# Extending the seven-product block scheme: a fifth pair in the gate projections, the output projection as two quads, and the re-timed setup, bank and slot use around them

A Trainium2 kernel in Tile, reviewed for correctness before it was run.

## The reference

~~~python
import jax, jax.numpy as jnp
from jax import lax
import numpy as np
D_MODEL = 2048
BATCH = 1
SEQ = 256
DEPTH = 1
N_ATT_HEADS = 8
HEAD_DIM = 128
ATT_WIDTH = N_ATT_HEADS * HEAD_DIM
MOBA_BLOCK = 256
MOBA_TOPK = 3
Q_CHUNK = 128
N_SGU_GROUPS = 8
SGU_GROUP_DIM = 128
SGU_WIDTH = N_SGU_GROUPS * SGU_GROUP_DIM
SGU_CHUNK = 128
IN_SPLITS = (ATT_WIDTH, ATT_WIDTH, ATT_WIDTH, ATT_WIDTH,
             SGU_WIDTH, SGU_WIDTH, SGU_WIDTH,
             D_MODEL, D_MODEL)
IN_WIDTH = 4 * ATT_WIDTH + 3 * SGU_WIDTH + 2 * D_MODEL
EPS = 1e-6
NEG_INF = -1e30
kernel_name = "hybrid_moba_gmlp_gated_layer"
def rms_norm(x, g):
    xf = x.astype(jnp.float32)
    y = xf * lax.rsqrt(jnp.mean(xf * xf, axis=-1, keepdims=True) + EPS)
    return (y * g.astype(jnp.float32)).astype(x.dtype)
def moba_attention(q, k, v):
    B, S, H, Dh = q.shape
    nb = -(-S // MOBA_BLOCK)
    s_pad = nb * MOBA_BLOCK
    topk = min(MOBA_TOPK, nb)
    nc = S // Q_CHUNK
    scale = Dh ** -0.5
    qh = q.transpose(0, 2, 1, 3)
    pad = ((0, 0), (0, 0), (0, s_pad - S), (0, 0))
    kh = jnp.pad(k.transpose(0, 2, 1, 3), pad)
    vh = jnp.pad(v.transpose(0, 2, 1, 3), pad)
    k_blocks = kh.reshape(B, H, nb, MOBA_BLOCK, Dh)
    v_blocks = vh.reshape(B, H, nb, MOBA_BLOCK, Dh)
    k_mean = jnp.mean(k_blocks.astype(jnp.float32), axis=3)
    q_chunks = qh.reshape(B, H, nc, Q_CHUNK, Dh).transpose(2, 0, 1, 3, 4)
    bi = jnp.arange(B)[:, None, None, None]
    hi = jnp.arange(H)[None, :, None, None]
    blk_ids = jnp.arange(nb)
    def one_chunk(args):
        qc, c = args
        q_pos = c * Q_CHUNK + jnp.arange(Q_CHUNK)
        cur = (c * Q_CHUNK) // MOBA_BLOCK
        gate = jnp.einsum('bhqd,bhnd->bhqn', qc.astype(jnp.float32), k_mean)
        gate = jnp.where(blk_ids < cur, gate, NEG_INF)
        _, idx = lax.top_k(gate, topk)
        valid = idx < cur
        k_sel = k_blocks[bi, hi, idx]
        v_sel = v_blocks[bi, hi, idx]
        s_past = jnp.einsum('bhqd,bhqknd->bhqkn', qc, k_sel,
                            preferred_element_type=jnp.float32) * scale
        s_past = jnp.where(valid[..., None], s_past, NEG_INF)
        k_own = lax.dynamic_index_in_dim(k_blocks, cur, axis=2, keepdims=False)
        v_own = lax.dynamic_index_in_dim(v_blocks, cur, axis=2, keepdims=False)
        s_own = jnp.einsum('bhqd,bhnd->bhqn', qc, k_own,
                           preferred_element_type=jnp.float32) * scale
        key_pos = cur * MOBA_BLOCK + jnp.arange(MOBA_BLOCK)
        s_own = jnp.where(key_pos[None, :] <= q_pos[:, None], s_own, NEG_INF)
        logits = jnp.concatenate(
            [s_past.reshape(B, H, Q_CHUNK, topk * MOBA_BLOCK), s_own], axis=-1)
        p = jax.nn.softmax(logits, axis=-1)
        p_past = p[..., :topk * MOBA_BLOCK].reshape(B, H, Q_CHUNK, topk, MOBA_BLOCK)
        p_own = p[..., topk * MOBA_BLOCK:]
        o = (jnp.einsum('bhqkn,bhqknd->bhqd', p_past.astype(v_sel.dtype), v_sel)
             + jnp.einsum('bhqn,bhnd->bhqd', p_own.astype(v_own.dtype), v_own))
        return o.astype(qc.dtype)
    out = lax.map(one_chunk, (q_chunks, jnp.arange(nc, dtype=jnp.int32)))
    return out.transpose(1, 0, 3, 2, 4).reshape(B, S, H * Dh)
def spatial_gating(u, v, v_norm_g, w_s, b_s):
    B, S, _ = u.shape
    n = S // SGU_CHUNK
    vg = rms_norm(v.reshape(B, S, N_SGU_GROUPS, SGU_GROUP_DIM), v_norm_g)
    vg = vg.reshape(B, n, SGU_CHUNK, N_SGU_GROUPS, SGU_GROUP_DIM)
    causal = jnp.tril(jnp.ones((SGU_CHUNK, SGU_CHUNK), dtype=bool))
    w = jnp.where(causal[None], w_s, jnp.zeros((), w_s.dtype))
    mixed = jnp.einsum('gts,bnsgc->bntgc', w, vg) + b_s.T[:, :, None]
    return u * mixed.reshape(B, S, SGU_WIDTH)
def hybrid_layer(x, norm_g, w_in, q_norm_g, k_norm_g, sgu_norm_g, w_s, b_s,
                 w_proj_a, w_proj_b, w_out):
    B, S, _ = x.shape
    h = rms_norm(x, norm_g)
    proj = h @ w_in
    cuts = [int(c) for c in np.cumsum(IN_SPLITS)[:-1]]
    q, k, v, z_a, u_b, v_b, z_b, g_a, g_b = jnp.split(proj, cuts, axis=-1)
    q = rms_norm(q.reshape(B, S, N_ATT_HEADS, HEAD_DIM), q_norm_g)
    k = rms_norm(k.reshape(B, S, N_ATT_HEADS, HEAD_DIM), k_norm_g)
    v = v.reshape(B, S, N_ATT_HEADS, HEAD_DIM)
    att = moba_attention(q, k, v)
    y_a = (att * jax.nn.silu(z_a)) @ w_proj_a
    sgu = spatial_gating(jax.nn.gelu(u_b), jax.nn.gelu(v_b), sgu_norm_g, w_s, b_s)
    y_b = (sgu * jax.nn.silu(z_b)) @ w_proj_b
    merged = jax.nn.sigmoid(g_a) * y_a + jax.nn.sigmoid(g_b) * y_b
    return x + merged @ w_out
def setup_inputs(seed: int = 0) -> dict:
    key = jax.random.key(seed)
    ks = jax.random.split(key, 12)
    f32 = jnp.float32
    x = jax.random.normal(ks[0], (BATCH, SEQ, D_MODEL), f32)
    norm_g = 1.0 + 0.02 * jax.random.normal(ks[1], (DEPTH, D_MODEL), f32)
    w_in = jax.random.normal(ks[2], (DEPTH, D_MODEL, IN_WIDTH), f32) * D_MODEL ** -0.5
    q_norm_g = 1.0 + 0.02 * jax.random.normal(ks[3], (DEPTH, HEAD_DIM), f32)
    k_norm_g = 1.0 + 0.02 * jax.random.normal(ks[4], (DEPTH, HEAD_DIM), f32)
    sgu_norm_g = 1.0 + 0.02 * jax.random.normal(ks[5], (DEPTH, SGU_GROUP_DIM), f32)
    w_spatial = jax.random.normal(ks[6], (DEPTH, N_SGU_GROUPS, SGU_CHUNK, SGU_CHUNK), f32) * SGU_CHUNK ** -0.5
    b_spatial = 1.0 + 0.1 * jax.random.normal(ks[7], (DEPTH, N_SGU_GROUPS, SGU_CHUNK), f32)
    w_proj_a = jax.random.normal(ks[8], (DEPTH, ATT_WIDTH, D_MODEL), f32) * ATT_WIDTH ** -0.5
    w_proj_b = jax.random.normal(ks[9], (DEPTH, SGU_WIDTH, D_MODEL), f32) * SGU_WIDTH ** -0.5
    w_out = jax.random.normal(ks[10], (DEPTH, D_MODEL, D_MODEL), f32) * D_MODEL ** -0.5
    return {"x": x, "norm_g": norm_g, "w_in": w_in, "q_norm_g": q_norm_g,
            "k_norm_g": k_norm_g, "sgu_norm_g": sgu_norm_g, "w_spatial": w_spatial,
            "b_spatial": b_spatial, "w_proj_a": w_proj_a, "w_proj_b": w_proj_b,
            "w_out": w_out}
def reference(x, norm_g, w_in, q_norm_g, k_norm_g, sgu_norm_g, w_spatial, b_spatial,
              w_proj_a, w_proj_b, w_out):
    for l in range(DEPTH):
        x = hybrid_layer(x, norm_g[l], w_in[l], q_norm_g[l], k_norm_g[l], sgu_norm_g[l],
                         w_spatial[l], b_spatial[l], w_proj_a[l], w_proj_b[l], w_out[l])
    return x
_drawn_inputs = setup_inputs
def setup_inputs(seed=0):
    import zlib
    import numpy as np
    out = dict(_drawn_inputs(seed))
    spreads = {}
    factors = {'norm_g': 6.342, 'q_norm_g': 8.0, 'k_norm_g': 8.0, 'sgu_norm_g': 8.0, 'b_spatial': 2.845}
    for name, (base, spread) in spreads.items():
        noise = np.random.default_rng([zlib.crc32(name.encode()), seed]).standard_normal(out[name].shape)
        drawn = base * np.exp(spread * noise) if base else spread * noise
        out[name] = __import__('jax').numpy.asarray(drawn.astype(out[name].dtype))
    for name, factor in factors.items():
        out[name] = (out[name] * factor).astype(out[name].dtype)
    return out
~~~

## The kernel before

This version passed the check below.

~~~python
from contextlib import ExitStack
import numpy as np
import concourse.bacc as bacc
import concourse.bass as bass
import concourse.tile as tile
from concourse import mybir
from concourse.bass_utils import run_bass_kernel_spmd
from concourse.masks import make_identity
from concourse._compat import with_exitstack
F32 = mybir.dt.float32
F32R = mybir.dt.float32r
BF16 = mybir.dt.bfloat16
U8 = mybir.dt.uint8
AF = mybir.ActivationFunctionType
ALU = mybir.AluOpType
AX = mybir.AxisListType
P = 128
S = 256
D = 2048
KT = D // P
H = 8
EPS = 1e-6
NEG_INF = -1e30
ATT_SCALE = P ** -0.5
WORDS = 2048
B = 512
COLS = {"q": 0, "k": 1024, "v": 2048, "za": 3072, "ub": 4096, "vb": 5120, "zb": 6144,
        "ga": 7168, "gb": 9216}
SK = (0, 1, 2, 3)
MIXED = (4, 5, 0, 1, 6, 2, 3, 7)
PLAIN = (0, 1, 2, 3, 4, 5, 6, 7)
NVEC = KT + 2 + H
def schedule():
    s = []
    def quad(name, c, order):
        s.extend(("quad", name, c, kp, n) for n, kp in enumerate(order))
    quad("q", 0, PLAIN)
    for name in ("k", "v", "za", "vb", "ub", "zb"):
        quad(name, 0, MIXED)
    for c in range(4):
        quad("g", c, MIXED)
        s.extend(("proj", "proj", c, q, q) for q in range(4))
    for c in range(4):
        s.extend(("out", "out", c, q, q) for q in range(4))
    return s
@with_exitstack
def hybrid_layer_kernel(
    ctx: ExitStack,
    tc: tile.TileContext,
    w: bass.AP,
    xT: bass.AP,
    x: bass.AP,
    wsT: bass.AP,
    sg: bass.AP,
    out: bass.AP,
):
    nc = tc.nc
    G = schedule()
    NG = len(G)
    const = ctx.enter_context(tc.tile_pool(name="const", bufs=1))
    big = ctx.enter_context(tc.tile_pool(name="big", bufs=10))
    unit = ctx.enter_context(tc.tile_pool(name="unit", bufs=10))
    wpool = ctx.enter_context(tc.tile_pool(name="wpool", bufs=6))
    small = ctx.enter_context(tc.tile_pool(name="small", bufs=4))
    psum = ctx.enter_context(tc.tile_pool(name="psum", bufs=1, space=bass.MemoryType.PSUM))
    def slot(dtype, name):
        return big.tile([P, WORDS], dtype, tag="big", name=name)
    def u(name, dtype=F32):
        return unit.tile([P, B], dtype, tag="u", name=name)
    def bank(b, name):
        return psum.tile([P, B], F32, tag=f"b{b}", name=name)
    def f(ap):
        return ap.bitcast(F32)
    raw, wh, wl, th, tl = {}, {}, {}, {}, {}
    def strassen(i):
        return i < NG and G[i][0] == "quad" and G[i][1] != G[0][1] and G[i][3] in SK
    def load_piece(i, a, b):
        nc.sync.dma_start(raw[i][:, a:b], w[i, :, a:b])
    def new_raw(i):
        raw[i] = wpool.tile([P, WORDS], F32, tag="raw", bufs=4, name=f"raw{i}")
    def load(i, pieces=1):
        if i >= NG:
            return
        new_raw(i)
        n = WORDS // pieces
        for a in range(pieces):
            load_piece(i, a * n, (a + 1) * n)
    def halve(h, l, r):
        nc.scalar.copy(h, r)
        nc.vector.tensor_tensor(l, r, f(h), op=ALU.subtract)
    def split(i, pieces=1, js=None):
        if i >= NG:
            return
        r = raw[i]
        if not strassen(i):
            if i not in wh:
                wh[i] = wpool.tile([P, WORDS], F32R, tag="wh", bufs=3, name=f"wh{i}")
                wl[i] = wpool.tile([P, WORDS], F32R, tag="wl", bufs=3, name=f"wl{i}")
            n = WORDS // pieces
            for j in js or range(pieces):
                sl = slice(j * n, (j + 1) * n)
                halve(wh[i][:, sl], wl[i][:, sl], r[:, sl])
            return
        t = wpool.tile([P, WORDS], F32, tag="raw", bufs=4, name=f"t{i}")
        two = t[:, 0:2 * B].rearrange("p (a n) -> p a n", a=2)
        nc.vector.tensor_tensor(two, r[:, B:3 * B].rearrange("p (a n) -> p a n", a=2),
                                r[:, None, 0:B].to_broadcast([P, 2, B]), op=ALU.add)
        nc.vector.tensor_tensor(t[:, 2 * B:3 * B], t[:, 0:B], r[:, 2 * B:3 * B], op=ALU.add)
        nc.vector.tensor_tensor(t[:, 3 * B:], t[:, 2 * B:3 * B], r[:, 3 * B:], op=ALU.add)
        wh[i] = wpool.tile([P, 3 * B], F32R, tag="whp", bufs=2, name=f"whp{i}")
        wl[i] = wpool.tile([P, 3 * B], F32R, tag="wlp", bufs=2, name=f"wlp{i}")
        halve(wh[i], wl[i], r[:, B:])
        th[i] = wpool.tile([P, WORDS], F32R, tag="wh", bufs=3, name=f"th{i}")
        tl[i] = wpool.tile([P, WORDS], F32R, tag="wl", bufs=3, name=f"tl{i}")
        halve(th[i], tl[i], t)
    X = {}
    def heads(ap):
        return ap.rearrange("p (h d) -> p h d", d=P)
    xv = const.tile([P, NVEC + S], F32, name="xv")
    vec = xv[:, 0:NVEC]
    xt = [slot(F32, f"xt{i}").rearrange("p (k t) -> p k t", t=S) for i in range(2)]
    xu_h, xu_l = [], []
    def load_x(p0, p1):
        nc.sync.dma_start(xt[p0 // 8][:, p0 % 8:(p1 - 1) % 8 + 1, :],
                          xT[:, NVEC + p0 * S:NVEC + p1 * S].rearrange("p (k t) -> p k t", t=S))
    new_raw(0)
    nc.sync.dma_start(xv, xT[:, 0:NVEC + S])
    load_piece(0, 0, B)
    load_piece(0, B, 2 * B)
    load_x(1, 2)
    load_piece(0, 2 * B, WORDS)
    load_x(2, 4)
    load(1, pieces=2)
    load_x(4, 8)
    load(2, pieces=2)
    load_x(8, 12)
    load(3)
    load_x(12, 16)
    xn = [slot(F32, f"xnat{m}") for m in range(2)]
    for m in range(2):
        nc.sync.dma_start(xn[m], x[m * P:(m + 1) * P, :])
    for i in range(2):
        xu_h.append(slot(F32R, f"xuh{i}").rearrange("p (k t) -> p k t", t=S))
        xu_l.append(slot(F32R, f"xul{i}").rearrange("p (k t) -> p k t", t=S))
    warm = unit.tile([P, B], BF16, tag="u", name="warm")
    nc.vector.memset(warm, 0.0)
    ps_w = bank(0, "ps_w")
    for _ in range(8):
        nc.tensor.matmul(ps_w, warm[:, 0:P], warm, start=True, stop=True)
    def split_x(kp, js=None):
        i, a = kp // 4, 2 * (kp % 4)
        for j in js or range(2):
            src = xv[:, NVEC:] if kp + j == 0 else xt[i][:, a + j, :]
            nc.scalar.activation(xt[i][:, a + j, :], src, AF.Copy, scale=vec[:, 2 * kp + j:2 * kp + j + 1])
        sl = slice(a + js[0], a + js[0] + 1) if js else slice(a, a + 2)
        src = xt[i][:, sl, :]
        nc.scalar.copy(xu_h[i][:, sl, :], src)
        nc.vector.tensor_tensor(xu_l[i][:, sl, :], src, f(xu_h[i][:, sl, :]), op=ALU.subtract)
    ident = const.tile([P, P], F32, name="ident")
    make_identity(nc, ident)
    mhalf = const.tile([P, 8], F32, name="mhalf")
    nc.gpsimd.memset(mhalf, -0.5)
    tri_f = u("tri_f").rearrange("p (h t) -> p h t", t=P)
    nc.gpsimd.memset(tri_f, 1.0)
    nc.gpsimd.affine_select(out=tri_f, in_=tri_f, pattern=[[0, 4], [-1, P]], base=0,
                            channel_multiplier=1, compare_op=ALU.is_ge, fill=0.0)
    tri = const.tile([P, 4, P], U8, name="tri")
    nc.gpsimd.tensor_copy(tri, tri_f)
    gain = const.tile([P, P], F32, name="gain")
    def load_mix():
        X["ws"] = [u(f"ws{c}") for c in range(2)]
        for c in range(2):
            t = heads(X["ws"][c])
            nc.sync.dma_start(t, wsT[:, 4 * c:4 * c + 4, :])
            nc.gpsimd.affine_select(out=t, in_=t, pattern=[[0, 4], [1, P]], base=0,
                                    channel_multiplier=-1, compare_op=ALU.is_ge, fill=0.0)
        nc.sync.dma_start(gain, bass.AP(tensor=sg.tensor, offset=sg.offset, ap=[[0, P], [1, P]]))
    rstd = const.tile([P, 2], F32, name="rstd")
    R = xv[:, NVEC:]
    ssum = const.tile([P, 2], F32, name="ssum")
    def rsqrt(dst, src, n, count):
        ms = small.tile([P, 8], F32, tag="ms", name="ms")
        nc.vector.tensor_scalar(ms[:, :n], src, 1.0 / count, EPS, op0=ALU.mult, op1=ALU.add)
        nc.gpsimd.tensor_tensor(dst, ms[:, :n], mhalf[:, :n], op=ALU.pow)
    def stats():
        for m in range(2):
            nc.scalar.activation(xn[m], xn[m], AF.Square, accum_out=ssum[:, m:m + 1])
        rsqrt(rstd, ssum, 2, D)
    def stats_row():
        ps = bank(0, "ps_R")
        for m in range(2):
            nc.tensor.transpose(ps[:, m * P:(m + 1) * P], rstd[:, m:m + 1].to_broadcast([P, P]), ident)
        nc.scalar.copy(R, ps[:, 0:S])
    xh, xl = [None, None], [None, None]
    Fs, Fh, Fl = None, None, None
    def normalise(i):
        src = xt[i]
        nc.vector.tensor_tensor(src, src, R[:, None, :].to_broadcast([P, 8, S]), op=ALU.mult)
    def halves_x(i):
        xh[i] = slot(F32R, f"xh{i}").rearrange("p (k t) -> p k t", t=S)
        xl[i] = slot(F32R, f"xl{i}").rearrange("p (k t) -> p k t", t=S)
        nc.scalar.copy(xh[i], xt[i])
        nc.vector.tensor_tensor(xl[i], xt[i], f(xh[i]), op=ALU.subtract)
    def forms():
        nonlocal Fs
        Fs = slot(F32, "F").rearrange("p (a k t) -> p a k t", a=4, t=P)
        X = xt[0].rearrange("p (k h) t -> p k h t", h=2)
        a11, a12, a21, a22 = X[:, :, 0, 0:P], X[:, :, 1, 0:P], X[:, :, 0, P:], X[:, :, 1, P:]
        F = [Fs[:, a] for a in range(4)]
        nc.vector.tensor_tensor(F[0], a22, a21, op=ALU.subtract)
        nc.vector.scalar_tensor_tensor(F[1], F[0], -1.0, a11, op0=ALU.mult, op1=ALU.subtract)
        nc.vector.tensor_tensor(F[2], a11, a21, op=ALU.subtract)
        nc.vector.tensor_tensor(F[3], a12, F[1], op=ALU.add)
    def halves_f():
        nonlocal Fh, Fl
        Fh = slot(F32R, "Fh").rearrange("p (a k t) -> p a k t", a=4, t=P)
        Fl = slot(F32R, "Fl").rearrange("p (a k t) -> p a k t", a=4, t=P)
        nc.scalar.copy(Fh, Fs)
        nc.vector.tensor_tensor(Fl, Fs, f(Fh), op=ALU.subtract)
    def three(acc, hi, lo, bh, bl, start, stop, first=False):
        order = ((lo, bh), (hi, bh), (hi, bl))
        if first:
            order = ((hi, bh), (lo, bh), (hi, bl))
        for n, (a, b) in enumerate(order):
            nc.tensor.matmul(acc, a, b, start=(start and n == 0), stop=(stop and n == 2))
    BLK = {"12": 0, "11": 1, "22": 2, "21": 3}
    def direct(L, hs, ls, i, kp, start, stop):
        t, a = kp // 4, 2 * (kp % 4)
        order = [(c, kh) for c in range(4) for kh in range(2)]
        if i == 0:
            order = [(c, kh) for kh in range(2) for col in (1, 0) for c in (col, 2 + col)]
        for c, kh in order:
            r, col = c // 2, c % 2
            hi = hs[t][:, a + kh, r * P:(r + 1) * P]
            lo = ls[t][:, a + kh, r * P:(r + 1) * P]
            o = BLK[f"{kh + 1}{col + 1}"] * B
            three(L[c], hi, lo, wh[i][:, o:o + B], wl[i][:, o:o + B], start and kh == 0, stop and kh == 1,
                  first=(i == 0))
    def seven(E, L, i, kp, first, last, started):
        a = 2 * (kp % 4)
        def A(kh, r):
            return xh[0][:, a + kh, r * P:(r + 1) * P], xl[0][:, a + kh, r * P:(r + 1) * P]
        def Fm(n):
            return Fh[:, n, kp % 4, :], Fl[:, n, kp % 4, :]
        def W(b):
            o = (BLK[b] - 1) * B
            return wh[i][:, o:o + B], wl[i][:, o:o + B]
        def T(n):
            return th[i][:, n * B:(n + 1) * B], tl[i][:, n * B:(n + 1) * B]
        for acc, (hi, lo), (bh, bl) in ((L[0], A(1, 0), W("21")), (L[1], Fm(3), W("22")), (L[2], A(1, 1), T(3))):
            three(acc, hi, lo, bh, bl, not started, False)
        for acc, (hi, lo), (bh, bl) in ((E[0], A(0, 0), W("11")), (E[1], Fm(1), T(2)), (E[2], Fm(2), T(1)),
                                       (E[3], Fm(0), T(0))):
            three(acc, hi, lo, bh, bl, first, last)
    def early(E, name):
        c11, h, c22, c12 = (u(f"{name}_{n}") for n in ("c11", "h", "c22", "c12"))
        nc.scalar.copy(c11, E[0])
        nc.vector.tensor_tensor(h, E[1], c11, op=ALU.add)
        nc.vector.tensor_tensor(c12, E[3], h, op=ALU.add)
        nc.vector.tensor_tensor(h, E[2], h, op=ALU.add)
        nc.vector.tensor_tensor(c22, E[3], h, op=ALU.add)
        return c11, c12, h, c22
    def final(L, e):
        c11, c12, h, c22 = e
        nc.vector.tensor_tensor(c11, L[0], c11, op=ALU.add)
        nc.vector.tensor_tensor(c12, L[1], c12, op=ALU.subtract)
        nc.vector.tensor_tensor(h, L[2], h, op=ALU.add)
        nc.vector.tensor_tensor(c22, L[3], c22, op=ALU.subtract)
        return [[c11, c12], [h, c22]]
    def sums(C, name):
        for m in range(2):
            for c in range(2):
                ss = small.tile([P, 4], F32, tag="ss", bufs=8, name="ss")
                junk = u("junk")
                for h in range(4):
                    nc.scalar.activation(junk[:, h * P:(h + 1) * P], C[m][c][:, h * P:(h + 1) * P], AF.Square,
                                         accum_out=ss[:, h:h + 1])
                rs = small.tile([P, 4], F32, tag="rs", bufs=8, name="rs")
                rsqrt(rs, ss, 4, P)
                X["rs", name, m, c] = rs
    def norm_qk(name):
        C = X[name]
        for m in range(2):
            for c in range(2):
                for h in range(4):
                    sl = C[m][c][:, h * P:(h + 1) * P]
                    nc.scalar.activation(sl, sl, AF.Copy, scale=X["rs", name, m, c][:, h:h + 1])
    def norm_v():
        C = X["vb"]
        for m in range(2):
            for c in range(2):
                for h in range(4):
                    sl = C[m][c][:, h * P:(h + 1) * P]
                    nc.vector.scalar_tensor_tensor(sl, sl, X["rs", "vb", m, c][:, h:h + 1], gain,
                                                   op0=ALU.mult, op1=ALU.mult)
    def func(name, fn):
        for m in range(2):
            for c in range(2):
                nc.scalar.activation(X[name][m][c], X[name][m][c], fn)
    def transpose4(b, src, name):
        ps = bank(b, name)
        for h in range(4):
            nc.tensor.transpose(ps[:, h * P:(h + 1) * P], src[:, h * P:(h + 1) * P], ident)
        return ps.rearrange("p (h t) -> p h t", t=P)
    def turn_qk(name, banks):
        dst = X[name + "T"] = slot(F32, name + "T").rearrange("p (h t) -> p h t", t=S)
        col = KT + (0 if name == "q" else 1)
        for n, (m, c) in enumerate(((0, 0), (1, 0), (0, 1), (1, 1))):
            ps = transpose4(banks[n], X[name][m][c], f"ps_{name}T{m}{c}")
            nc.scalar.activation(dst[:, 4 * c:4 * c + 4, m * P:(m + 1) * P], ps, AF.Copy, scale=vec[:, col:col + 1])
    def score(banks):
        X["S1"] = slot(F32, "S1").rearrange("p (h t) -> p h t", t=S)
        for hg in range(2):
            X["S0", hg] = u(f"S0{hg}").rearrange("p (h t) -> p h t", t=P)
            nc.gpsimd.memset(X["S0", hg], NEG_INF)
        nc.gpsimd.memset(X["S1"][:, :, P:], NEG_INF)
        qT, kT = X["qT"], X["kT"]
        n = 0
        for hg in range(2):
            for c, b in ((0, 0), (1, 0), (1, 1)):
                ps = bank(banks[n % 4], f"ps_s{c}{hg}{b}")
                n += 1
                for h in range(4):
                    nc.tensor.matmul(ps[:, h * P:(h + 1) * P], qT[:, 4 * hg + h, c * P:(c + 1) * P],
                                     kT[:, 4 * hg + h, b * P:(b + 1) * P], start=True, stop=True)
                pv = ps.rearrange("p (h t) -> p h t", t=P)
                dst = X["S0", hg] if c == 0 else X["S1"][:, 4 * hg:4 * hg + 4, b * P:(b + 1) * P]
                if b < c:
                    nc.scalar.copy(dst, pv)
                else:
                    nc.vector.copy_predicated(dst, tri, pv)
    def softmax(hg):
        for c in range(2):
            s = X["S0", hg] if c == 0 else X["S1"][:, 4 * hg:4 * hg + 4, :]
            mx = small.tile([P, 4], F32, tag="mx", name="mx")
            nc.vector.reduce_max(mx, s, axis=AX.X)
            nm = small.tile([P, 4], F32, tag="nm", name="nm")
            nc.vector.tensor_scalar_mul(nm, mx, -ATT_SCALE)
            sm = small.tile([P, 4], F32, tag="sm", name="sm")
            for h in range(4):
                nc.scalar.activation(s[:, h, :], s[:, h, :], AF.Exp, bias=nm[:, h:h + 1], scale=ATT_SCALE,
                                     accum_out=sm[:, h:h + 1])
            rc = X["rc", c, hg] = small.tile([P, 4], F32, tag="rc", bufs=4, name="rc")
            nc.vector.reciprocal(rc, sm)
    def turn_p(hg, banks):
        pt = X["PT", hg] = slot(F32, f"PT{hg}")[:, 0:12 * P].rearrange("p (n h t) -> p n h t", n=3, t=P)
        for n, (c, b) in enumerate(((0, 0), (1, 0), (1, 1))):
            s = X["S0", hg] if c == 0 else X["S1"][:, 4 * hg:4 * hg + 4, :]
            ps = bank(banks[n], f"ps_p{hg}{n}")
            for h in range(4):
                nc.tensor.transpose(ps[:, h * P:(h + 1) * P], s[:, h, b * P:(b + 1) * P], ident)
            nc.scalar.copy(pt[:, n], ps.rearrange("p (h t) -> p h t", t=P))
    def attend(hg, banks):
        v, pt = X["v"], X["PT", hg]
        for c in range(2):
            ps = bank(banks[c], f"ps_a{hg}{c}")
            for h in range(4):
                sl = slice(h * P, (h + 1) * P)
                nc.tensor.matmul(ps[:, sl], pt[:, c, h, :], v[0][hg][:, sl], start=True, stop=(c == 0))
                if c == 1:
                    nc.tensor.matmul(ps[:, sl], pt[:, 2, h, :], v[1][hg][:, sl], start=False, stop=True)
            za = X["za"][c][hg]
            for h in range(4):
                sl = slice(h * P, (h + 1) * P)
                nc.vector.scalar_tensor_tensor(za[:, sl], ps[:, sl], X["rc", c, hg][:, h:h + 1], za[:, sl],
                                               op0=ALU.mult, op1=ALU.mult)
    def mix(banks):
        for c in range(2):
            for m in range(2):
                vn = X["vb"][m][c]
                ps = bank(banks[2 * c + m], f"ps_m{c}{m}")
                for j in range(4):
                    sl = slice(j * P, (j + 1) * P)
                    nc.tensor.matmul(ps[:, sl], X["ws"][c][:, sl], vn[:, sl], start=True, stop=True)
                for j in range(4):
                    sl = slice(j * P, (j + 1) * P)
                    g = KT + 2 + 4 * c + j
                    nc.scalar.activation(vn[:, sl], ps[:, sl], AF.Identity, bias=vec[:, g:g + 1])
    def spatial():
        for m in range(2):
            for c in range(2):
                nc.vector.tensor_tensor(X["ub"][m][c], X["ub"][m][c], X["vb"][m][c], op=ALU.mult)
    def gate_b():
        for m in range(2):
            for c in range(2):
                nc.vector.tensor_tensor(X["zb"][m][c], X["zb"][m][c], X["ub"][m][c], op=ALU.mult)
    def halves(dst_h, dst_l, ps):
        nc.scalar.copy(dst_h, ps)
        nc.vector.tensor_tensor(dst_l, ps, f(dst_h), op=ALU.subtract)
    def turn_z(name, banks):
        X[name + "h"] = slot(F32R, name + "h").rearrange("p (k t) -> p k t", t=S)
        X[name + "l"] = slot(F32R, name + "l").rearrange("p (k t) -> p k t", t=S)
        for n, (m, c) in enumerate(((0, 0), (1, 0), (0, 1), (1, 1))):
            ps = transpose4(banks[n % len(banks)], X[name][m][c], f"ps_{name}{m}{c}")
            d = (slice(None), slice(4 * c, 4 * c + 4), slice(m * P, (m + 1) * P))
            halves(X[name + "h"][d], X[name + "l"][d], ps)
    def turn_m(c, banks):
        t = slot(F32R, f"mT{c}").rearrange("p (a k t) -> p a k t", a=2, t=S)
        X["mT", c] = t
        for m in range(2):
            ps = transpose4(banks[m], X["m", c][m], f"ps_mT{c}{m}")
            halves(t[:, 0, :, m * P:(m + 1) * P], t[:, 1, :, m * P:(m + 1) * P], ps)
    def merge(c, Y):
        g = X["g", c]
        for m in range(2):
            nc.vector.tensor_tensor(g[m][0], Y[m], g[m][0], op=ALU.mult)
        for m in range(2):
            nc.vector.tensor_tensor(g[m][1], Y[2 + m], g[m][1], op=ALU.mult)
            nc.vector.tensor_tensor(g[m][0], g[m][0], g[m][1], op=ALU.add)
        X["m", c] = [g[0][0], g[1][0]]
    def mm_rows(acc, hl, i, kts, k0, first, last, by_row=False):
        order = [(kk, m) for kk in range(4) for m in range(2)]
        if by_row:
            order = [(kk, m) for m in range(2) for kk in range(4)]
        for kk, m in order:
            hi, lo = hl(k0 + kk, m)
            three(acc[m], hi, lo, wh[i][:, kk * B:(kk + 1) * B], wl[i][:, kk * B:(kk + 1) * B],
                  first and kk == 0, last and kk == 3)
    xres = {}
    def load_res(c):
        for m in range(2):
            xres[c, m] = u(f"xres{c}{m}")
            nc.scalar.dma_start(xres[c, m], x[m * P:(m + 1) * P, c * B:(c + 1) * B])
    def post_out(c, m, acc):
        o = xres[c, m]
        pieces = 2 if (c, m) == (3, 1) else 1
        n = B // pieces
        for a in range(pieces):
            sl = slice(a * n, (a + 1) * n)
            nc.vector.tensor_tensor(o[:, sl], acc[:, sl], o[:, sl], op=ALU.add)
            nc.sync.dma_start(out[m * P:(m + 1) * P, c * B + a * n:c * B + (a + 1) * n], o[:, sl])
    first = {}
    for i, g in enumerate(G):
        first.setdefault((g[1], g[2]), i)
    later = {}
    def at(i, fn, *a):
        later.setdefault(i, []).append((fn, a))
    free = {}
    def aux(fn, *a, n0=0, n1=4):
        fn(*a, free["banks"][n0:n1])
    i0 = first["q", 0]
    at(i0 + 2, stats)
    at(i0 + 3, stats_row)
    at(i0 + 4, normalise, 1)
    at(i0 + 4, halves_x, 1)
    at(i0 + 5, normalise, 0)
    at(i0 + 5, forms)
    at(i0 + 6, halves_x, 0)
    at(i0 + 6, halves_f)
    i0 = first["k", 0]
    at(i0 + 1, sums, None, "q")
    at(i0 + 3, norm_qk, "q")
    i0 = first["v", 0]
    at(i0 + 0, turn_qk, "q", None)
    at(i0 + 1, sums, None, "k")
    at(i0 + 3, norm_qk, "k")
    i0 = first["za", 0]
    at(i0 + 0, turn_qk, "k", None)
    at(i0 + 1, score, None)
    at(i0 + 2, softmax, 0)
    at(i0 + 2, softmax, 1)
    i0 = first["vb", 0]
    at(i0 + 0, turn_p, 0, None)
    at(i0 + 0, turn_p, 1, None)
    at(i0 + 0, func, "za", AF.Silu)
    at(i0 + 1, attend, 0, None)
    at(i0 + 1, attend, 1, None)
    at(i0 + 3, load_mix)
    i0 = first["ub", 0]
    at(i0 + 0, turn_z, "za", None)
    at(i0 + 1, func, "vb", AF.Gelu_apprx_tanh)
    at(i0 + 2, sums, None, "vb")
    at(i0 + 4, norm_v)
    i0 = first["zb", 0]
    at(i0 + 0, mix, None)
    at(i0 + 1, func, "ub", AF.Gelu_apprx_tanh)
    at(i0 + 2, spatial)
    i0 = first["g", 0]
    at(i0 + 1, func, "zb", AF.Silu)
    at(i0 + 2, gate_b)
    at(first["proj", 0] + 0, turn_z, "zb", "late")
    at(first["proj", 3] + 1, turn_m, 0, "L01")
    at(first["proj", 3] + 1, turn_m, 1, "L23")
    at(first["proj", 3] + 3, turn_m, 2, "L23")
    at(first["out", 0] + 1, turn_m, 3, "L23")
    for c in range(4):
        at(first["out", 0] + 4 * c - 2, load_res, c)
    ordered = ExitStack()
    ordered.enter_context(tc.manual_schedule(engines={mybir.EngineType.Activation, mybir.EngineType.DVE}))
    split_x(0, [0])
    split(0, 4, [0])
    split(0, 4, [1])
    split_x(0, [1])
    split(0, 4, [2])
    split(0, 4, [3])
    for kp in range(1, 4):
        split_x(kp)
        if kp < 2:
            split(kp, 4)
    E, L = [0, 2, 4, 3], [1, 5, 6, 7]
    e = None
    for i, (kind, name, c, kp, n) in enumerate(G):
        if i == 8:
            ordered.close()
        if i:
            load(i + 3)
        split(i + 2, 2 if i == 0 else 1)
        if i < 4:
            split_x(i + 4)
        plain = i < 8
        if kind == "quad":
            if n == 0:
                if i and G[i - 1][0] == "quad":
                    E, L = L, E
                Lt = [bank(b, f"acc_{name}{c}_{j}") for j, b in enumerate(L)]
                Et = None
            if not plain and kp in SK and Et is None:
                Et = [bank(b, f"seven_{name}{c}_{j}") for j, b in enumerate(E)]
            if kp in SK and not plain:
                seven(Et, Lt, i, kp, kp == SK[0], kp == SK[-1], n > 0)
                if kp == SK[-1]:
                    e = early(Et, f"{name}{c}")
            else:
                direct(Lt, xu_h if plain else xh, xu_l if plain else xl, i, kp, n == 0, n == 7)
            if n == 7:
                if plain:
                    X[name] = [[u(f"{name}{m}{j}") for j in range(2)] for m in range(2)]
                    for j in range(4):
                        nc.scalar.activation(X[name][j // 2][j % 2], Lt[j], AF.Copy, scale=rstd[:, j // 2:j // 2 + 1])
                elif name == "g":
                    X["g", c] = final(Lt, e)
                    for m in range(2):
                        for j in range(2):
                            nc.scalar.activation(X["g", c][m][j], X["g", c][m][j], AF.Sigmoid)
                else:
                    X[name] = final(Lt, e)
        elif kind == "proj":
            if n % 2 == 0:
                Y = (Y if n else []) + [bank(E[n + m], f"y{n}_{c}{m}") for m in range(2)]
            z = ("za", "zb")[n // 2]
            def hl(k, m):
                return (X[z + "h"][:, k, m * P:(m + 1) * P], X[z + "l"][:, k, m * P:(m + 1) * P])
            mm_rows(Y[n // 2 * 2:], hl, i, None, 4 * (n % 2), n % 2 == 0, n % 2 == 1)
            if n == 3:
                merge(c, Y)
        else:
            if n == 0:
                ob = (L[0:2], L[2:4], E[0:2], E[2:4])[c]
                acc = [bank(b, f"acc_out{c}_{m}") for m, b in enumerate(ob)]
            def hl(k, m):
                t = X["mT", k // 4]
                return t[:, 0, k % 4, m * P:(m + 1) * P], t[:, 1, k % 4, m * P:(m + 1) * P]
            mm_rows(acc, hl, i, None, 4 * n, n == 0, n == 3, by_row=(i == NG - 1))
            if n == 3:
                for m in range(2):
                    post_out(c, m, acc[m])
        for fn, a in later.pop(i, []):
            a = list(a)
            if fn is sums:
                a[0] = X[a[1]]
            elif a and fn in (turn_qk, score, turn_p, attend, turn_z, mix, turn_m):
                if a[-1] is None:
                    a[-1] = list(E)
                    if fn is turn_p and a[0] == 1:
                        a[-1] = [E[3], E[0], E[1]]
                    if fn is attend:
                        a[-1] = E[2 * a[0]:]
                elif a[-1] == "late":
                    a[-1] = E[2:4]
                elif a[-1] == "L01":
                    a[-1] = L[0:2]
                elif a[-1] == "L23":
                    a[-1] = L[2:4]
            fn(*a)
def weight_stream(w_in, w_proj_a, w_proj_b, w_out):
    g = []
    wi = w_in.reshape(KT, P, -1)
    wo = w_out.reshape(KT, P, -1)
    pa = w_proj_a.reshape(8, P, -1)
    pb = w_proj_b.reshape(8, P, -1)
    for kind, name, c, kp, n in schedule():
        if kind == "quad":
            if name == "g":
                c0 = [COLS["ga"] + c * B, COLS["gb"] + c * B]
            else:
                c0 = [COLS[name], COLS[name] + B]
            blk = {f"{a + 1}{b + 1}": wi[kp + 8 * a, :, c0[b]:c0[b] + B] for a in range(2) for b in range(2)}
            g.append(np.concatenate([blk["12"], blk["11"], blk["22"], blk["21"]], axis=1))
        else:
            src = wo if kind == "out" else (pa, pb)[n // 2]
            q = n if kind == "out" else n % 2
            g.append(src[4 * q:4 * q + 4, :, c * B:(c + 1) * B].transpose(1, 0, 2).reshape(P, WORDS))
    return np.ascontiguousarray(np.stack(g))
def kernel(x, norm_g, w_in, q_norm_g, k_norm_g, sgu_norm_g, w_spatial, b_spatial,
           w_proj_a, w_proj_b, w_out):
    x = np.asarray(x)
    xs = x[0]
    pair = [kp + 8 * h for kp in range(8) for h in range(2)]
    ins = {
        "w": weight_stream(*(np.asarray(a)[0] for a in (w_in, w_proj_a, w_proj_b, w_out))),
        "xT": np.ascontiguousarray(np.concatenate(
            [np.asarray(norm_g)[0].reshape(KT, P)[pair].T, np.asarray(q_norm_g)[0][:, None],
             np.asarray(k_norm_g)[0][:, None], np.asarray(b_spatial)[0].T,
             xs.reshape(S, KT, P)[:, pair].transpose(2, 1, 0).reshape(P, KT * S)], axis=1)),
        "x": np.ascontiguousarray(xs),
        "wsT": np.ascontiguousarray(np.asarray(w_spatial)[0].transpose(2, 0, 1)),
        "sg": np.ascontiguousarray(np.asarray(sgu_norm_g)[0]),
    }
    nc = bacc.Bacc("TRN2", target_bir_lowering=False, num_devices=1)
    args = [nc.dram_tensor(f"in_{n}", a.shape, mybir.dt.from_np(a.dtype), kind="ExternalInput").ap()
            for n, a in ins.items()]
    args.append(nc.dram_tensor("out_0", (S, D), F32, kind="ExternalOutput").ap())
    with tile.TileContext(nc) as tc:
        hybrid_layer_kernel(tc, *args)
    r = run_bass_kernel_spmd(nc, [{f"in_{n}": a for n, a in ins.items()}], core_ids=[0])
    return r.results[0]["out_0"].reshape(x.shape)
~~~

## The change

The change spends fewer matmuls by using the seven-product (Strassen–Winograd) scheme in more places. Each gate quad now also treats pair 4 this way, with its four operand forms kept in the block of `xh[0]`/`xl[0]` that the scheme never reads. The output projection becomes two 1024-column quads with four seven-product pairs each, fed from merged activations laid out like `xh`. The residual is folded into the early combination. Statistics and normalisation move a little earlier, and the fourth accumulator bank of a quad is claimed only at the first direct step.

~~~diff
--- before.py
+++ after.py
@@ -27,8 +27,10 @@
 COLS = {"q": 0, "k": 1024, "v": 2048, "za": 3072, "ub": 4096, "vb": 5120, "zb": 6144,
         "ga": 7168, "gb": 9216}
 SK = (0, 1, 2, 3)
 MIXED = (4, 5, 0, 1, 6, 2, 3, 7)
+GATE = (5, 0, 1, 6, 2, 3, 4, 7)
+OUT = ((0, 1, 4, 2, 5, 3, 6, 7), (4, 0, 1, 5, 2, 3, 6, 7))
 PLAIN = (0, 1, 2, 3, 4, 5, 6, 7)
 NVEC = KT + 2 + H
 def schedule():
     s = []
@@ -37,12 +39,12 @@
     quad("q", 0, PLAIN)
     for name in ("k", "v", "za", "vb", "ub", "zb"):
         quad(name, 0, MIXED)
     for c in range(4):
-        quad("g", c, MIXED)
+        quad("g", c, GATE)
         s.extend(("proj", "proj", c, q, q) for q in range(4))
-    for c in range(4):
-        s.extend(("out", "out", c, q, q) for q in range(4))
+    for c in range(2):
+        quad("out", c, OUT[c])
     return s
 @with_exitstack
 def hybrid_layer_kernel(
     ctx: ExitStack,
@@ -72,9 +74,11 @@
     def f(ap):
         return ap.bitcast(F32)
     raw, wh, wl, th, tl = {}, {}, {}, {}, {}
     def strassen(i):
-        return i < NG and G[i][0] == "quad" and G[i][1] != G[0][1] and G[i][3] in SK
+        if i >= NG or G[i][0] != "quad" or G[i][1] == G[0][1]:
+            return False
+        return G[i][3] in SK or (G[i][1] == "g" and G[i][3] == 4)
     def load_piece(i, a, b):
         nc.sync.dma_start(raw[i][:, a:b], w[i, :, a:b])
     def new_raw(i):
         raw[i] = wpool.tile([P, WORDS], F32, tag="raw", bufs=4, name=f"raw{i}")
@@ -133,13 +137,13 @@
     load(1, pieces=2)
     load_x(4, 8)
     load(2, pieces=2)
     load_x(8, 12)
-    load(3)
     load_x(12, 16)
     xn = [slot(F32, f"xnat{m}") for m in range(2)]
-    for m in range(2):
-        nc.sync.dma_start(xn[m], x[m * P:(m + 1) * P, :])
+    nc.sync.dma_start(xn[0], x[0:P, :])
+    load(3)
+    nc.sync.dma_start(xn[1], x[P:S, :])
     for i in range(2):
         xu_h.append(slot(F32R, f"xuh{i}").rearrange("p (k t) -> p k t", t=S))
         xu_l.append(slot(F32R, f"xul{i}").rearrange("p (k t) -> p k t", t=S))
     warm = unit.tile([P, B], BF16, tag="u", name="warm")
@@ -191,33 +195,42 @@
         for m in range(2):
             nc.tensor.transpose(ps[:, m * P:(m + 1) * P], rstd[:, m:m + 1].to_broadcast([P, P]), ident)
         nc.scalar.copy(R, ps[:, 0:S])
     xh, xl = [None, None], [None, None]
-    Fs, Fh, Fl = None, None, None
     def normalise(i):
         src = xt[i]
         nc.vector.tensor_tensor(src, src, R[:, None, :].to_broadcast([P, 8, S]), op=ALU.mult)
     def halves_x(i):
         xh[i] = slot(F32R, f"xh{i}").rearrange("p (k t) -> p k t", t=S)
         xl[i] = slot(F32R, f"xl{i}").rearrange("p (k t) -> p k t", t=S)
         nc.scalar.copy(xh[i], xt[i])
         nc.vector.tensor_tensor(xl[i], xt[i], f(xh[i]), op=ALU.subtract)
-    def forms():
-        nonlocal Fs
-        Fs = slot(F32, "F").rearrange("p (a k t) -> p a k t", a=4, t=P)
-        X = xt[0].rearrange("p (k h) t -> p k h t", h=2)
-        a11, a12, a21, a22 = X[:, :, 0, 0:P], X[:, :, 1, 0:P], X[:, :, 0, P:], X[:, :, 1, P:]
+    def spare(t):
+        return t.rearrange("p (k h) t -> p k h t", h=2)[:, :, 0, P:]
+    def forms_4():
+        Fs = u("F4").rearrange("p (a k t) -> p a k t", a=4, t=P)
+        four_forms(Fs, xt[1][:, 0:2, :])
+        X["F4"] = Fs[:, :, 0]
+    def halves_4():
+        nc.scalar.copy(spare(xh[0]), X["F4"])
+        nc.vector.tensor_tensor(spare(xl[0]), X["F4"], f(spare(xh[0])), op=ALU.subtract)
+    def forms(src, name):
+        Fs = slot(F32, f"F{name}").rearrange("p (a k t) -> p a k t", a=4, t=P)
+        four_forms(Fs, src)
+        X["F", name] = Fs
+    def four_forms(Fs, src):
+        X4 = src.rearrange("p (k h) t -> p k h t", h=2)
+        a11, a12, a21, a22 = X4[:, :, 0, 0:P], X4[:, :, 1, 0:P], X4[:, :, 0, P:], X4[:, :, 1, P:]
         F = [Fs[:, a] for a in range(4)]
         nc.vector.tensor_tensor(F[0], a22, a21, op=ALU.subtract)
         nc.vector.scalar_tensor_tensor(F[1], F[0], -1.0, a11, op0=ALU.mult, op1=ALU.subtract)
         nc.vector.tensor_tensor(F[2], a11, a21, op=ALU.subtract)
         nc.vector.tensor_tensor(F[3], a12, F[1], op=ALU.add)
-    def halves_f():
-        nonlocal Fh, Fl
-        Fh = slot(F32R, "Fh").rearrange("p (a k t) -> p a k t", a=4, t=P)
-        Fl = slot(F32R, "Fl").rearrange("p (a k t) -> p a k t", a=4, t=P)
-        nc.scalar.copy(Fh, Fs)
-        nc.vector.tensor_tensor(Fl, Fs, f(Fh), op=ALU.subtract)
+    def halves_f(name):
+        Fh = X["Fh", name] = slot(F32R, f"Fh{name}").rearrange("p (a k t) -> p a k t", a=4, t=P)
+        Fl = X["Fl", name] = slot(F32R, f"Fl{name}").rearrange("p (a k t) -> p a k t", a=4, t=P)
+        nc.scalar.copy(Fh, X["F", name])
+        nc.vector.tensor_tensor(Fl, X["F", name], f(Fh), op=ALU.subtract)
     def three(acc, hi, lo, bh, bl, start, stop, first=False):
         order = ((lo, bh), (hi, bh), (hi, bl))
         if first:
             order = ((hi, bh), (lo, bh), (hi, bl))
@@ -233,16 +246,18 @@
             r, col = c // 2, c % 2
             hi = hs[t][:, a + kh, r * P:(r + 1) * P]
             lo = ls[t][:, a + kh, r * P:(r + 1) * P]
             o = BLK[f"{kh + 1}{col + 1}"] * B
-            three(L[c], hi, lo, wh[i][:, o:o + B], wl[i][:, o:o + B], start and kh == 0, stop and kh == 1,
+            three(L[c], hi, lo, wh[i][:, o:o + B], wl[i][:, o:o + B], start[c == 3] and kh == 0, stop and kh == 1,
                   first=(i == 0))
-    def seven(E, L, i, kp, first, last, started):
+    def seven(E, L, i, kp, first, last, started, hs, ls, Fh, Fl):
         a = 2 * (kp % 4)
         def A(kh, r):
-            return xh[0][:, a + kh, r * P:(r + 1) * P], xl[0][:, a + kh, r * P:(r + 1) * P]
+            return hs[kp // 4][:, a + kh, r * P:(r + 1) * P], ls[kp // 4][:, a + kh, r * P:(r + 1) * P]
         def Fm(n):
-            return Fh[:, n, kp % 4, :], Fl[:, n, kp % 4, :]
+            if kp == 4:
+                return spare(hs[0])[:, n], spare(ls[0])[:, n]
+            return Fh[:, n, kp, :], Fl[:, n, kp, :]
         def W(b):
             o = (BLK[b] - 1) * B
             return wh[i][:, o:o + B], wl[i][:, o:o + B]
         def T(n):
@@ -251,22 +266,26 @@
             three(acc, hi, lo, bh, bl, not started, False)
         for acc, (hi, lo), (bh, bl) in ((E[0], A(0, 0), W("11")), (E[1], Fm(1), T(2)), (E[2], Fm(2), T(1)),
                                        (E[3], Fm(0), T(0))):
             three(acc, hi, lo, bh, bl, first, last)
-    def early(E, name):
+    def early(E, name, res=None):
         c11, h, c22, c12 = (u(f"{name}_{n}") for n in ("c11", "h", "c22", "c12"))
         nc.scalar.copy(c11, E[0])
         nc.vector.tensor_tensor(h, E[1], c11, op=ALU.add)
         nc.vector.tensor_tensor(c12, E[3], h, op=ALU.add)
         nc.vector.tensor_tensor(h, E[2], h, op=ALU.add)
         nc.vector.tensor_tensor(c22, E[3], h, op=ALU.add)
+        if res:
+            for t, r, op in ((c11, res[0], ALU.add), (c12, res[1], ALU.subtract), (h, res[2], ALU.add),
+                             (c22, res[3], ALU.subtract)):
+                nc.vector.tensor_tensor(t, t, r, op=op)
         return c11, c12, h, c22
+    def final_one(L, e, j, sl=slice(0, B)):
+        nc.vector.tensor_tensor(e[j][:, sl], L[j][:, sl], e[j][:, sl], op=ALU.subtract if j % 2 else ALU.add)
     def final(L, e):
+        for j in range(4):
+            final_one(L, e, j)
         c11, c12, h, c22 = e
-        nc.vector.tensor_tensor(c11, L[0], c11, op=ALU.add)
-        nc.vector.tensor_tensor(c12, L[1], c12, op=ALU.subtract)
-        nc.vector.tensor_tensor(h, L[2], h, op=ALU.add)
-        nc.vector.tensor_tensor(c22, L[3], c22, op=ALU.subtract)
         return [[c11, c12], [h, c22]]
     def sums(C, name):
         for m in range(2):
             for c in range(2):
@@ -394,13 +413,20 @@
             ps = transpose4(banks[n % len(banks)], X[name][m][c], f"ps_{name}{m}{c}")
             d = (slice(None), slice(4 * c, 4 * c + 4), slice(m * P, (m + 1) * P))
             halves(X[name + "h"][d], X[name + "l"][d], ps)
     def turn_m(c, banks):
-        t = slot(F32R, f"mT{c}").rearrange("p (a k t) -> p a k t", a=2, t=S)
-        X["mT", c] = t
-        for m in range(2):
-            ps = transpose4(banks[m], X["m", c][m], f"ps_mT{c}{m}")
-            halves(t[:, 0, :, m * P:(m + 1) * P], t[:, 1, :, m * P:(m + 1) * P], ps)
+        i = c % 2
+        for a in ("mh", "ml") + (("mf",) if i == 0 else ()):
+            if (a, i) not in X:
+                X[a, i] = slot(F32 if a == "mf" else F32R, f"{a}{i}").rearrange("p (k t) -> p k t", t=S)
+        for m in range(2):
+            ps = transpose4(banks[m % len(banks)], X["m", c][m], f"ps_mT{c}{m}")
+            d = (slice(None), slice(c // 2, 8, 2), slice(m * P, (m + 1) * P))
+            if i == 0:
+                nc.scalar.copy(X["mf", i][d], ps)
+            if i == 0 and c == 0 and m == 1:
+                continue
+            halves(X["mh", i][d], X["ml", i][d], ps)
     def merge(c, Y):
         g = X["g", c]
         for m in range(2):
             nc.vector.tensor_tensor(g[m][0], Y[m], g[m][0], op=ALU.mult)
@@ -417,19 +443,21 @@
             three(acc[m], hi, lo, wh[i][:, kk * B:(kk + 1) * B], wl[i][:, kk * B:(kk + 1) * B],
                   first and kk == 0, last and kk == 3)
     xres = {}
     def load_res(c):
-        for m in range(2):
-            xres[c, m] = u(f"xres{c}{m}")
-            nc.scalar.dma_start(xres[c, m], x[m * P:(m + 1) * P, c * B:(c + 1) * B])
-    def post_out(c, m, acc):
-        o = xres[c, m]
-        pieces = 2 if (c, m) == (3, 1) else 1
-        n = B // pieces
-        for a in range(pieces):
-            sl = slice(a * n, (a + 1) * n)
-            nc.vector.tensor_tensor(o[:, sl], acc[:, sl], o[:, sl], op=ALU.add)
-            nc.sync.dma_start(out[m * P:(m + 1) * P, c * B + a * n:c * B + (a + 1) * n], o[:, sl])
+        xres[c] = [u(f"xres{c}{j}") for j in range(4)]
+        for j, t in enumerate(xres[c]):
+            m, o = j // 2, (2 * c + j % 2) * B
+            nc.scalar.dma_start(t, x[m * P:(m + 1) * P, o:o + B])
+    def post_out(c, L, e):
+        for j in range(4):
+            m, o = j // 2, (2 * c + j % 2) * B
+            pieces = 2 if (c, j) == (1, 3) else 1
+            n = B // pieces
+            for a in range(pieces):
+                sl = slice(a * n, (a + 1) * n)
+                final_one(L, e, j, sl)
+                nc.sync.dma_start(out[m * P:(m + 1) * P, o + a * n:o + (a + 1) * n], e[j][:, sl])
     first = {}
     for i, g in enumerate(G):
         first.setdefault((g[1], g[2]), i)
     later = {}
@@ -438,16 +466,18 @@
     free = {}
     def aux(fn, *a, n0=0, n1=4):
         fn(*a, free["banks"][n0:n1])
     i0 = first["q", 0]
-    at(i0 + 2, stats)
+    at(i0 + 1, stats)
     at(i0 + 3, stats_row)
-    at(i0 + 4, normalise, 1)
+    at(i0 + 3, normalise, 1)
     at(i0 + 4, halves_x, 1)
     at(i0 + 5, normalise, 0)
-    at(i0 + 5, forms)
+    at(i0 + 4, forms_4)
+    at(i0 + 5, lambda: forms(xt[0], "x"))
     at(i0 + 6, halves_x, 0)
-    at(i0 + 6, halves_f)
+    at(i0 + 6, halves_f, "x")
+    at(i0 + 9, halves_4)
     i0 = first["k", 0]
     at(i0 + 1, sums, None, "q")
     at(i0 + 3, norm_qk, "q")
     i0 = first["v", 0]
@@ -479,13 +509,15 @@
     at(i0 + 1, func, "zb", AF.Silu)
     at(i0 + 2, gate_b)
     at(first["proj", 0] + 0, turn_z, "zb", "late")
     at(first["proj", 3] + 1, turn_m, 0, "L01")
-    at(first["proj", 3] + 1, turn_m, 1, "L23")
-    at(first["proj", 3] + 3, turn_m, 2, "L23")
-    at(first["out", 0] + 1, turn_m, 3, "L23")
-    for c in range(4):
-        at(first["out", 0] + 4 * c - 2, load_res, c)
+    at(first["proj", 3] + 1, turn_m, 2, "L23")
+    at(first["proj", 3] + 2, lambda: forms(X["mf", 0], "m"))
+    at(first["proj", 3] + 2, halves_f, "m")
+    at(first["proj", 3] + 2, turn_m, 1, "L01")
+    at(first["out", 0] + 0, turn_m, 3, "L3")
+    at(first["out", 0] + 0, load_res, 0)
+    at(first["out", 1] - 1, load_res, 1)
     ordered = ExitStack()
     ordered.enter_context(tc.manual_schedule(engines={mybir.EngineType.Activation, mybir.EngineType.DVE}))
     split_x(0, [0])
     split(0, 4, [0])
@@ -496,8 +528,16 @@
     for kp in range(1, 4):
         split_x(kp)
         if kp < 2:
             split(kp, 4)
+    def fac(name):
+        if name == "q":
+            return xu_h, xu_l
+        if name == "out":
+            return [X.get(("mh", i)) for i in range(2)], [X.get(("ml", i)) for i in range(2)]
+        return xh, xl
+    def direct22(i):
+        return any(not strassen(j) for j in range(i - G[i][4], i))
     E, L = [0, 2, 4, 3], [1, 5, 6, 7]
     e = None
     for i, (kind, name, c, kp, n) in enumerate(G):
         if i == 8:
@@ -511,23 +551,29 @@
         if kind == "quad":
             if n == 0:
                 if i and G[i - 1][0] == "quad":
                     E, L = L, E
-                Lt = [bank(b, f"acc_{name}{c}_{j}") for j, b in enumerate(L)]
+                Lt = [bank(b, f"acc_{name}{c}_{j}") for j, b in enumerate(L[:3])]
                 Et = None
-            if not plain and kp in SK and Et is None:
+            if len(Lt) == 3 and (plain or not strassen(i)):
+                Lt.append(bank(L[3], f"acc_{name}{c}_3"))
+            if strassen(i) and Et is None:
                 Et = [bank(b, f"seven_{name}{c}_{j}") for j, b in enumerate(E)]
-            if kp in SK and not plain:
-                seven(Et, Lt, i, kp, kp == SK[0], kp == SK[-1], n > 0)
-                if kp == SK[-1]:
-                    e = early(Et, f"{name}{c}")
+            if strassen(i):
+                last = 4 if name == "g" else SK[-1]
+                f8 = "m" if name == "out" else "x"
+                seven(Et, Lt, i, kp, kp == SK[0], kp == last, n > 0, *fac(name), X["Fh", f8], X["Fl", f8])
+                if kp == last:
+                    e = early(Et, f"{name}{c}", xres.get(c) if name == "out" else None)
             else:
-                direct(Lt, xu_h if plain else xh, xu_l if plain else xl, i, kp, n == 0, n == 7)
+                direct(Lt, *fac(name), i, kp, (n == 0, not direct22(i)), n == 7)
             if n == 7:
                 if plain:
                     X[name] = [[u(f"{name}{m}{j}") for j in range(2)] for m in range(2)]
                     for j in range(4):
                         nc.scalar.activation(X[name][j // 2][j % 2], Lt[j], AF.Copy, scale=rstd[:, j // 2:j // 2 + 1])
+                elif name == "out":
+                    post_out(c, Lt, e)
                 elif name == "g":
                     X["g", c] = final(Lt, e)
                     for m in range(2):
                         for j in range(2):
@@ -542,19 +588,8 @@
                 return (X[z + "h"][:, k, m * P:(m + 1) * P], X[z + "l"][:, k, m * P:(m + 1) * P])
             mm_rows(Y[n // 2 * 2:], hl, i, None, 4 * (n % 2), n % 2 == 0, n % 2 == 1)
             if n == 3:
                 merge(c, Y)
-        else:
-            if n == 0:
-                ob = (L[0:2], L[2:4], E[0:2], E[2:4])[c]
-                acc = [bank(b, f"acc_out{c}_{m}") for m, b in enumerate(ob)]
-            def hl(k, m):
-                t = X["mT", k // 4]
-                return t[:, 0, k % 4, m * P:(m + 1) * P], t[:, 1, k % 4, m * P:(m + 1) * P]
-            mm_rows(acc, hl, i, None, 4 * n, n == 0, n == 3, by_row=(i == NG - 1))
-            if n == 3:
-                for m in range(2):
-                    post_out(c, m, acc[m])
         for fn, a in later.pop(i, []):
             a = list(a)
             if fn is sums:
                 a[0] = X[a[1]]
@@ -570,8 +605,10 @@
                 elif a[-1] == "L01":
                     a[-1] = L[0:2]
                 elif a[-1] == "L23":
                     a[-1] = L[2:4]
+                elif a[-1] == "L3":
+                    a[-1] = L[3:4]
             fn(*a)
 def weight_stream(w_in, w_proj_a, w_proj_b, w_out):
     g = []
     wi = w_in.reshape(KT, P, -1)
@@ -581,16 +618,18 @@
     for kind, name, c, kp, n in schedule():
         if kind == "quad":
             if name == "g":
                 c0 = [COLS["ga"] + c * B, COLS["gb"] + c * B]
+            elif name == "out":
+                c0 = [2 * c * B, (2 * c + 1) * B]
             else:
                 c0 = [COLS[name], COLS[name] + B]
-            blk = {f"{a + 1}{b + 1}": wi[kp + 8 * a, :, c0[b]:c0[b] + B] for a in range(2) for b in range(2)}
+            src = wo if name == "out" else wi
+            blk = {f"{a + 1}{b + 1}": src[kp + 8 * a, :, c0[b]:c0[b] + B] for a in range(2) for b in range(2)}
             g.append(np.concatenate([blk["12"], blk["11"], blk["22"], blk["21"]], axis=1))
         else:
-            src = wo if kind == "out" else (pa, pb)[n // 2]
-            q = n if kind == "out" else n % 2
-            g.append(src[4 * q:4 * q + 4, :, c * B:(c + 1) * B].transpose(1, 0, 2).reshape(P, WORDS))
+            q = n % 2
+            g.append((pa, pb)[n // 2][4 * q:4 * q + 4, :, c * B:(c + 1) * B].transpose(1, 0, 2).reshape(P, WORDS))
     return np.ascontiguousarray(np.stack(g))
 def kernel(x, norm_g, w_in, q_norm_g, k_norm_g, sgu_norm_g, w_spatial, b_spatial,
            w_proj_a, w_proj_b, w_out):
     x = np.asarray(x)
~~~

## The check

The check is the build for the chip, then a run in the instruction-level simulator with its race detector on. The run must end, and the outputs must be finite and agree with the reference within bounds. The ways it can end:

A. it passes
B. a data race: two accesses to the same memory (SBUF, PSUM or DRAM) that nothing orders, a PSUM bank conflict among them
C. a semaphore race: a wait that different increments can meet, or an increment or clear that is not ordered with a wait and can change what the wait sees
D. deadlock or hang: instructions wait on each other for ever, whether the build finds the cycle, the simulator stops, or the run times out
E. NaN or inf turns up in an output or on the way
F. wrong values: finite, but they differ from the reference by more than the check allows
G. a read of memory that was never written or still holds another tile's data, or an access out of bounds
H. the build refuses the kernel: no space, an operand or instruction that the hardware rules do not allow, or a check of the builder such as low-precision accumulation
I. the chip stops the program with an error

## The review, before the run

**Accumulator flags (most delicate).** `seven` never writes `L[3]`, and `OUT[0]` opens with two seven-product steps.
- Banks L0–L2 start through `not started` at n=0.
- L3 starts through `start[c == 3] and kh == 0`, with `not direct22(i)`. At i=106 (n=2, kp 4), steps 104–105 are both strassen, so the flag is True. At i=108 and later it is False.
- `OUT[1]`, `GATE`, `MIXED` and `PLAIN` begin with a direct step, so all four banks start at n=0.
- Every order ends with kp 7, which is direct, so all four L banks get their stop.
- E starts at kp 0. It stops at kp 4 for g (n=6) and at kp 3 elsewhere; both are last among the strassen steps in their order.

**Banks.** There is no swap after a proj step, so g1–g3 and out0 keep E=[1,5,6,7], L=[0,2,4,3].
- `turn_m` 0, 2 and 1 use banks 0,2 / 4,3 / 0,2 at i=101–102, after `final` of g3 at 99.
- out0 takes 0,2,4 at 104. `turn_m(3)` uses only bank 3 ("L3"), twice in turn, before `acc_out0_3` is created at 106.
- out0's E banks wait for `merge(3)`. out1 swaps onto banks that `early` and `post_out` have emptied.

**Spare block.** `spare` is kh=0, tokens P: (a21). `seven` reads only A(0,0), A(1,0) and A(1,1). No direct step after q touches kp 0–3, so nothing else needs that block. `halves_4` at i=9 follows `halves_x(0)` at i=6, and the first reader is g0. The forms come from `xt[1][:, 0:2, :]` after `normalise(1)`, which itself follows `split_x(7)`.

**Merged layout.** Chunk c holds K-tiles 4c+j. Its pair half is c//2, its tile is c%2 and its position is 2j+c//2, which matches `slice(c // 2, 8, 2)`. The skipped write for c=0, m=1 leaves a21 of mh0/ml0 unwritten. Only a direct step on kp 0–3 would read it, and out has none. `mf` is copied before the `continue`, so `forms` reads fully written data.

**Slots, big (10).**
- During g: xh/xl (4), Fh/Fl (2), za (2), zb (2) = 10, as before.
- After 99 six are free, and two more after proj3 n=1. The new tiles mf, mh0, ml0, Fm, Fh, Fl, mh1 and ml1 are eight.
- At i=5–6, F and xh0/xl0 use xn and xt1 slots; Fh/Fl can use xu tiles finished at i=3.

**Slots, unit (10).** F4 + q(4) + four junk = 9 at i=9. g3 peaks at 6+4=10, as before. out: xres(4)+e(4) = 8, and later sets wait on tiles already consumed.

**Slots, whp/wlp (2).** `GATE` has three consecutive strassen steps (n=4,5,6). The split for n=6, issued in loop n=4, must wait for `seven` of n=4. That product needs only earlier ACT and DVE work, so this is a stall and not a cycle. wh/wl (3) and raw (4) still fit.

**Ordered region (i<8).** `stats` at i=1 blocks ACT on the xn[1] load. That DMA is issued before `load(4)` and needs no release, so it completes.

**Signs.** `final_one` subtracts for odd j. `early` subtracts the residual from c12 and c22, so L−(c−r)=L−c+r. The j→(m, column) map agrees in `load_res`, `post_out` and `weight_stream`. The output columns cover 0–2047.

**Numerics.** The three-term hi/lo products remain. The forms and weight sums are made in fp32 before splitting. Seven-product cancellation adds a small factor, and q/k, which feed the sharp softmax, are unchanged.

**Hardware rules.** Each DVE op has at most one PSUM input, each accumulator is one bank, and no DMA or GpSimd op touches PSUM. This agrees with the Trainium skill's "PSUM — Partial Sum Buffer" page. Pool sizes are unchanged.

**Least trusted:** the late start of `L[3]` in out0 together with bank 3's hand-over from `turn_m(3)`. The trace closes it. Behind it come the step-2 slice on a tile view and the whp wait.

A 0.88, B 0.01, C 0.01, D 0.03, E 0.01, F 0.03, G 0.01, H 0.02, I 0.00

Forecast: A.

## The result

The version passed the check. It also gave the right result on a Trainium2 chip.

## Why

The result shows that the version passes and is right on a chip. No run with a part left out is shown, so each "slip" below is worked from the code and was not run.

**Where the trips lie.** Seven quads of eight steps end at 55. Four rounds of eight gate and four projection steps end at 103. The two output quads are 104–111 and 112–119.

**Start of `L[3]`.** `seven` writes only `L[0]`, `L[1]`, `L[2]` and the E banks. `OUT[0]` opens with pairs 0 and 1, so the first write to `L[3]` is the direct step at 106, where n is 2. There `start[c == 3]` picks `not direct22(i)`. `direct22` looks at steps 104 and 105, both strassen, so the start flag is true. From 108 on it is false. With the old single flag `n == 0`, no matmul into that bank would have carried a start, and the group would have built on earlier bank state. The Trainium skill's PSUM page says such a group adds wherever an earlier matmul left the written bit set. The other quads, `OUT[1]` included, open with a direct step, so both flags agree there.

**Bank 3.** No swap happens after a projection step, so L is [0, 2, 4, 3] in the first output quad. Of L, only the three banks of `bank(b, f"acc_{name}{c}_{j}") for j, b in enumerate(L[:3])` are claimed at 104. `turn_m(3)` runs in that trip on "L3", uses bank 3 twice, and finishes in code order before `Lt.append(bank(L[3], ...))` at 106. Its result, in `mh1` and `ml1`, is first read by that same direct step. Had all four banks been written at 104, the transposes would have had no idle bank in L.

**The block that holds two things.** `spare` is the first K half with the second token half. Through `A`, `seven` reads `A(0, 0)`, `A(1, 0)` and `A(1, 1)`, never that block; it reads the block only through `spare`, for pair 4. After q the direct steps touch only pairs 4 to 7, in the other tile. `halves_x(0)` is issued at 6, `halves_4` at 9, and the first reader is gate pair 4 at 62. `xh[0]` is None until `halves_x(0)` makes it, so issuing `halves_4` first would have failed while the kernel was traced; had the tile been made earlier, `halves_x(0)` would have overwritten the forms with activations.

**The part of `mh0` never written.** The `continue` for c = 0, m = 1 leaves the same block of `mh0` and `ml0` empty. The output quads take pairs 0–3 only through `seven`, so nobody reads it. The copy into `mf` stands before the `continue`, so `forms` has all four blocks.

**The weight-half slots.** `GATE` has strassen steps at n = 4, 5 and 6, and `whp` has two slots. The split for n = 6 is issued at the top of trip n = 4. It waits for a slot whose holder is the n = 4 half, and that half's last readers, the matmuls of `seven`, come later in the code. Those matmuls need halves split in trip n = 2 and banks already open, so they do not depend on the waiter. The wait is a stall. How much time it costs is not shown.

**SBUF slots.** The merged phase asks for eight big tiles: `mh0`, `ml0`, `mf`, three forms tiles, `mh1` and `ml1`. Six are free after step 99, and the end of step 101 frees the two za tiles.

**Residual.** `final_one` subtracts e for odd j, and `early` subtracts the residual from those same tiles, so it comes out added. The residual goes in after c22 has been formed from h. One step earlier, c22 would have taken in h's residual. `load_res` is issued at 104 and 111, before `early` at 109 and 117. If it were later, `xres.get(c)` would return None and the residual would be dropped without an error.

**Not settled.** The size of the numerical margin is not shown, nor how close any pool comes to refusing.

## On a chip

The chip run was right here. On a chip the starting state of the accumulator bits matters: the Trainium skill's PSUM page says that within a process the written bits persist from whatever ran before on the core, and that the chip does not guard the accumulation rules, so a wrong start flag raises no error. That rests on the skill page and on the start flags in the code; how many chip runs were made is not shown.

## The review in hindsight

The forecast was right. The deciding step was working `not direct22(i)` out with trip numbers: "At i=106 (n=2, kp 4), steps 104–105 are both strassen, so the flag is True." Together with the bank 3 hand-over, that closed the place most likely to give wrong values.

The `whp` count was also taken the right way. It found that three strassen steps outrun two slots, then asked whether the holder's reader depends on the waiter, and found that it does not.

There is one small gap. The review checked the sign and the column map of the residual, but not that the tiles exist when `early` is called. `xres.get(c)` hides a missing load, so the order of `load_res` (104, 111) against the last seven-product step (109, 117) deserved a line. The order is right.

## What to carry to other kernels

When the order of steps in an accumulation changes, find for each bank the first matmul that really writes it and evaluate its start flag at that trip; banks of one group need not begin together. When a block is reused because "nobody reads it", list every reader of the whole tile, and place the last old write before the new one. When a run of steps grows longer than a tag's slots, put waiter and holder in code order and check whether the holder's last reader needs anything from the waiter, directly or through another wait: if it does, and no other slot of the tag can come free, it is a deadlock and not a stall.
